# A change to a kernel

A Trainium2 kernel in raw Bass. Each change is traced through the code before it is run; then its result is given, and at the end why.

## The inputs

From the reference program:

~~~python
D_MODEL = 1024
BATCH = 1
SEQ = 256
DEPTH = 2
HEAD_DIM = 64
N_MIXERS = 4
GROUP_HEADS = D_MODEL // HEAD_DIM // N_MIXERS
GROUP_WIDTH = GROUP_HEADS * HEAD_DIM
MIX_WIDTH = N_MIXERS * GROUP_WIDTH
MLA_Q_RANK = 256
MLA_KV_RANK = 128
MLA_NOPE = 64
MLA_ROPE = 32
MLA_V = HEAD_DIM
DIL_CONFIGS = ((128, 1), (512, 4), (2048, 16))
DIFF_QK = HEAD_DIM // 2
DIFF_V = HEAD_DIM
D_FF_DENSE = 2816
N_EXPERTS = 8
TOP_K = 2
D_FF_EXPERT = 3584
N_DENSE = (DEPTH + 1) // 2
N_MOE = DEPTH // 2
ROPE_THETA = 10000.0
NORM_EPS = 1e-6
BLOCK = 128
NEG_INF = -1e30
IN_SIZES = (MLA_Q_RANK, MLA_KV_RANK, MLA_ROPE,
            GROUP_WIDTH, GROUP_WIDTH, GROUP_WIDTH,
            GROUP_WIDTH, GROUP_WIDTH, GROUP_WIDTH, GROUP_HEADS,
            GROUP_WIDTH, GROUP_WIDTH, GROUP_WIDTH)
IN_WIDTH = 2724
kernel_name = 'hybrid_parallel_group_decoder'
_drawn_inputs = setup_inputs
def setup_inputs(seed: int = 0) -> dict:
    key = jax.random.key(seed)
    ks = jax.random.split(key, 24)
    gain = lambda k, shape: 1.0 + _normal(k, shape, 0.01)
    return {
        'x': _normal(ks[0], (BATCH, SEQ, D_MODEL), 1.0),
        'g_mix': gain(ks[1], (DEPTH, D_MODEL)),
        'w_in': _normal(ks[2], (DEPTH, D_MODEL, IN_WIDTH), D_MODEL ** -0.5),
        'b_forget': _normal(ks[3], (DEPTH, GROUP_HEADS), 0.1),
        'g_q_lat': gain(ks[4], (DEPTH, MLA_Q_RANK)),
        'g_kv_lat': gain(ks[5], (DEPTH, MLA_KV_RANK)),
        'w_uq': _normal(ks[6], (DEPTH, MLA_Q_RANK, GROUP_HEADS * (MLA_NOPE + MLA_ROPE)), MLA_Q_RANK ** -0.5),
        'w_ukv': _normal(ks[7], (DEPTH, MLA_KV_RANK, GROUP_HEADS * (MLA_NOPE + MLA_V)), MLA_KV_RANK ** -0.5),
        'lambda_q1': _normal(ks[8], (DEPTH, DIFF_QK), 0.1),
        'lambda_k1': _normal(ks[9], (DEPTH, DIFF_QK), 0.1),
        'lambda_q2': _normal(ks[10], (DEPTH, DIFF_QK), 0.1),
        'lambda_k2': _normal(ks[11], (DEPTH, DIFF_QK), 0.1),
        'g_diff_sub': gain(ks[12], (DEPTH, DIFF_V)),
        'w_out': _normal(ks[13], (DEPTH, MIX_WIDTH, D_MODEL), MIX_WIDTH ** -0.5),
        'g_ffn': gain(ks[14], (DEPTH, D_MODEL)),
        'w_ffn_gate': _normal(ks[15], (N_DENSE, D_MODEL, D_FF_DENSE), D_MODEL ** -0.5),
        'w_ffn_up': _normal(ks[16], (N_DENSE, D_MODEL, D_FF_DENSE), D_MODEL ** -0.5),
        'w_ffn_down': _normal(ks[17], (N_DENSE, D_FF_DENSE, D_MODEL), D_FF_DENSE ** -0.5),
        'w_router': _normal(ks[18], (N_MOE, D_MODEL, N_EXPERTS), D_MODEL ** -0.5),
        'w_exp_gate': _normal(ks[19], (N_MOE, N_EXPERTS, D_MODEL, D_FF_EXPERT), D_MODEL ** -0.5),
        'w_exp_up': _normal(ks[20], (N_MOE, N_EXPERTS, D_MODEL, D_FF_EXPERT), D_MODEL ** -0.5),
        'w_exp_down': _normal(ks[21], (N_MOE, N_EXPERTS, D_FF_EXPERT, D_MODEL), D_FF_EXPERT ** -0.5),
        'g_final': gain(ks[22], (D_MODEL,)),
    }
def setup_inputs(seed=0):
    import zlib
    import numpy as np
    out = dict(_drawn_inputs(seed))
    spreads = {}
    factors = {'g_mix': 3.965,
     'g_q_lat': 8.0,
     'g_kv_lat': 8.0,
     'g_diff_sub': 16.034,
     'g_final': 31.929,
     'g_ffn': 5.279}
    for name, (base, spread) in spreads.items():
        noise = np.random.default_rng([zlib.crc32(name.encode()), seed]).standard_normal(out[name].shape)
        drawn = base * np.exp(spread * noise) if base else spread * noise
        out[name] = jnp.asarray(drawn.astype(out[name].dtype))
    for name, factor in factors.items():
        out[name] = (out[name] * factor).astype(out[name].dtype)
    return out
~~~

## The kernel

This version passes the check below. Parts that the changes do not touch are left out, as marked.

~~~python
import math
from contextlib import ExitStack
import concourse.bass as bass
import numpy as np
from concourse import mybir
F32 = mybir.dt.float32
F32R = mybir.dt.float32r
I32 = mybir.dt.int32
U32 = mybir.dt.uint32
ALU = mybir.AluOpType
ACT = mybir.ActivationFunctionType
AX = mybir.AxisListType
P = 128
D_MODEL, SEQ, DEPTH = 1024, 256, 2
TILES = SEQ // P
KC = D_MODEL // P
HEADS, HEAD_DIM = 4, 64
# ... lines 18 to 22 left out
D_FF, D_FF_EXPERT, EXPERTS = 2816, 3584, 8
# ... lines 24 to 32 left out
NZ = len(Z_COLS)
RING = 7
SLOT = 4096
FW = 512
FF_STEPS = -(-D_FF // FW)
EX_STEPS = D_FF_EXPERT // FW
# ... lines 39 to 43 left out
JOBS = (("D", 0, 8, 0, 128), ("D", 1, 4, 0, 256), ("D", 1, 4, 4, 256), ("A", 0, 4, 0, 128),
# ... lines 45 to 48 left out
YCOL = {"A": 0, "B": GROUP, "C": 2 * GROUP, "D": 3 * GROUP}
D_JOBS = 3
PE_ORDER = """
Z.0.0 Z.0.1 Z.1 Z.2.0 Z.2.1 Z.3 Z.4.0 Z.4.1 Z.5 Z.6 Z.7 LT.0 LT.1 Z.8.0 Z.8.1 Z.9 LM.0 LM.1 Z.10 Z.11
QD.0 QD.1 Z.12.0 Z.12.1 Z.13 S.0 Z.14 S.1 Z.15 S.2 Z.16.0 T.0.0 Z.16.1 Z.17 T.1.0 V.0 QA.0 QA.1 Z.18 QA.2 QA.3 Z.19
S.3 T.2.0 V.1 Z.20.0 Z.20.1 Z.21 T.3.0 S.4 V.2 QB.0 QB.1 Z.22 CS Z.23 T.4.0 S.5 V.3 T.4.1 QC.0 QC.1 S.6 QC.2 T.5.0 QC.3
V.4 S.7 Y0.0 Y0.1 T.6.0 V.5 W.24 T.6.1 W.25 S.8 T.7.0 V.6 W.26 W.27 YB T.8.0 V.7 T.8.1 W.28.0 YC.0 W.29.0 V.8
W.30.0 W.31.0 YC.1 W.28.1 W.30.1 NT.0 W.29.1 NT.1 NT.2
# ... lines 57 to 66 stand in the diff
""".split()
DVE_END = ("X.0 X.1 N.0 NTe.0 X.2 hTl.0 NTe.1 NTe.2 X.3 hTl.1 hTl.2 NTe.3 hTl.3 N.1 N.2 N.3".split(),
           "X.0 X.1 N.0 NTe.0 X.2 NTe.1 NTe.2 HN.0.0 HN.0.1 RT.0 X.3 PL.0 NTe.3 RT.1 HN.1.0 PL.1 HN.1.1 N.1 XL.0 XL.1 N.2 N.3".split())
# ... lines 70 to 76 stand in the diff
""".split()
ACT_END = ("N.0 hTh.0 hTh.1 hTh.2 hTh.3 N.1 SQ.0 SQ.1 N.2 N.3".split(),
           "N.0 SQ.0 N.1 SQ.1 N.2 N.3 XH.0 XH.1".split())
W_UNITS = [(0, (6, 7)), (0, (0, 1)), (1, (6, 7)), (1, (0, 1)), (0, (2, 3)), (1, (2, 3)), (0, (4, 5)), (1, (4, 5))]
MIX_UNITS = 4 * NZ + len(W_UNITS)
def step_of(text):
    name, *at = text.split(".")
    return name, [int(n) for n in at]
# ... lines 85 to 93 left out
def spot(k, s):
    g, _, n, _, _ = JOBS[k]
# ... lines 96 to 98 left out
def head_blocks(k):
    g, _, n, _, nk = JOBS[k]
    heads = range(n) if g != "D" else range(0, n, 2)
    nh = len(heads)
    all_ = [(spot(k, s), kb, kb * nh + i) for kb in range(nk // P) for i, s in enumerate(heads)]
# ... lines 104 to 107 left out
def _constants():
# ... lines 109 to 111 left out
    parts = [
# ... lines 113 to 123 left out
    for half in (16, 32):
        inv = np.float32(10000.0) ** (-np.arange(half, dtype=np.float32) / np.float32(half))
        for t in range(TILES):
            ang = (np.arange(P, dtype=np.float32)[:, None] + P * t) * inv[None, :].astype(np.float32)
            parts += [(f"cos{half}_{t}", np.cos(ang)), (f"sin{half}_{t}", np.sin(ang)),
                      (f"nsin{half}_{t}", -np.sin(ang))]
    at = 0
    for name, a in parts:
        CONST[name] = (at, a.shape[1])
        at += a.shape[1]
    return np.ascontiguousarray(np.concatenate([a for _, a in parts], axis=1).astype(np.float32))
CONSTANTS = _constants()
ALL = slice(None)
def plan_chunks(w):
    chunks = []
    def rows(src):
        return src.rearrange("(c p) f -> p c f", p=P)
    for l in range(DEPTH):
        for c in range(NZ):
            a, b = Z_COLS[c]
            if c == 2:
                chunks.append([(0, (2, HEADS * QK_A), ALL, rows(w["w_uq"][l])),
                               (2 * HEADS * QK_A, (1, 2 * GROUP), ALL, rows(w["w_ukv"][l]))])
            if c == 2:
                chunks.append([(0, (KC, b - a + HEADS), slice(0, b - a), rows(w["w_in"][l][:, a:b])),
                               (0, (KC, b - a + HEADS), slice(b - a, None),
                                rows(w["w_in"][l][:, FCOL:FCOL + HEADS]))])
            else:
                chunks.append([(0, (KC, b - a), ALL, rows(w["w_in"][l][:, a:b]))])
        for h in range(2):
            chunks.append([(0, (KC, FW), ALL, rows(w["w_out"][l][:, h * FW:(h + 1) * FW]))])
        if l == 0:
            for kind, s in ff_order(FF_STEPS):
                a, b = s * FW, min((s + 1) * FW, D_FF)
                if kind == "d":
                    chunks.append([(0, ((b - a) // P, D_MODEL), ALL, rows(w["w_ffn_down"][0][a:b, :]))])
                else:
# ... lines 161 to 172 stand in the diff
    out = []
    for s in range(steps):
        out += [("g", s), ("u", s)]
        if s:
            out.append(("d", s - 1))
    return out + [("d", steps - 1)]
UNITS = 4
# ... lines 180 to 185 left out
L_CHUNKS = NZ + 1 + 2
FF_AT = L_CHUNKS
L1_AT = L_CHUNKS + 3 * FF_STEPS
EX_AT = L1_AT + L_CHUNKS
# ... lines 190 to 192 left out
EX_POS = {c: i for i, c in enumerate(ff_order(EX_STEPS))}
FF_POS = {c: FF_AT + i for i, c in enumerate(ff_order(FF_STEPS))}
# ... lines 195 to 203 left out
FF_UNIT = {c: FF_BASE + sum(ff_quarters(s) for _, s in ff_order(FF_STEPS)[:i]) for i, c in enumerate(ff_order(FF_STEPS))}
# ... lines 205 to 213 left out
def chunk_slot(n):
    return SLOT_OF[n] if n < EX_AT else EX_SLOTS[(n - EX_AT) % RING]
def units_through(n):
    if FF_AT <= n < L1_AT:
        kind, s = ff_order(FF_STEPS)[n - FF_AT]
# ... lines 219 to 222 left out
    return mixer_unit(l, 4 * NZ + max(j for j, u in enumerate(W_UNITS) if u[0] == int(name[1])) + 1)
def build(nc, w, out):
    chunks = plan_chunks(w)
    assert len(chunks) == EX_AT
    landed, fill = [], [0] * RING
    for n, loads in enumerate(chunks):
# ... lines 229 to 234 left out
    for c in range(EX_CHUNKS):
        fill[chunk_slot(EX_AT + c)] += 16
        landed_ex.append(fill[chunk_slot(EX_AT + c)])
    EX_LAND = 16 * EX_CHUNKS // RING
    with ExitStack() as ctx:
        def sb(name, shape, dt=F32):
            return ctx.enter_context(nc.sbuf_tensor(name, shape, dt))
        def sem(name):
            return ctx.enter_context(nc.semaphore(name))
        ps = ctx.enter_context(nc.psum_tensor("ps", [P, 8, 512], F32))
        mixer_mem = ExitStack()
        def mx(name, shape, dt=F32):
            return mixer_mem.enter_context(nc.sbuf_tensor(name, shape, dt))
        ring_a = sb("ring_a", [P, RING_A, SLOT])
        split = sb("split", [P, UNITS, 2, 1024], F32R)
# ... lines 250 to 255 left out
        const = sb("const", [P, CONSTANTS.shape[1]])
# ... lines 257 to 267 left out
        rstd = sb("rstd", [P, 6, TILES])
# ... lines 269 to 283 left out
        route = sb("route", [P, 4, TILES])
# ... lines 285 to 296 left out
        E = mx("E", [P, 2, 1024])
        pT = mx("pT", [P, 2, 8, P])
        qA = z[:, :, 0:HEADS * QK_A]
        latn = E[:, :, :].rearrange("p a b -> p (a b)")[:, 0:TILES * 384].rearrange("p (t n) -> p t n", t=TILES)
# ... lines 301 to 331 left out
        z0_in = [sem(f"z0_in{u}") for u in range(4)]
# ... lines 333 to 345 left out
        def per_layer(name):
            return [sem(f"{name}_{l}") for l in range(DEPTH)]
# ... lines 348 to 390 left out
        logit_ps, top_done, route_exp, chosen_done = sem("logit_ps"), sem("top_done"), sem("route_exp"), sem("chosen_done")
# ... lines 392 to 420 left out
        def bc(ap, axis, shape):
            return ap.unsqueeze(axis).to_broadcast(shape)
# ... lines 423 to 425 left out
        def mixer_part(l, j):
# ... lines 427 to 433 left out
            return n, ks, wid, slot_view(n, 0, (KC, wid))[:, ks[0]:ks[0] + 2, :]
        def slot_view(n, first, shape):
            a, b = shape
            return slot_buf(n)[:, first:first + a * b].rearrange("p (a b) -> p a b", a=a)
        def score_places(k):
            g, _, n, _, _ = JOBS[k]
            banks = ps[:, 2 if g == "D" else 4:6, :]
            return banks.rearrange("p a b -> p (a b)").rearrange("p (s n) -> p s n", s=n)
        def ex_unit(u, cols=1024):
            return split[:, u % UNITS, 0, 0:cols], split[:, u % UNITS, 1, 0:cols]
        def as_block(ap, n):
            return ap.rearrange("p (a b) -> p a b", a=n)
        def ff_parts(kind, s):
            n, nq = FF_POS[(kind, s)], ff_quarters(s)
            if kind == "d":
                w_c = slot_view(n, 0, (nq, D_MODEL))
                return [(FF_UNIT[(kind, s)] + q, w_c[:, q:q + 1, :]) for q in range(nq)]
            w_c = slot_view(n, 0, (KC, nq * P))
            return [(FF_UNIT[(kind, s)] + q, w_c[:, :, q * P:(q + 1) * P]) for q in range(nq)]
        def ex_part(c, u):
            return slot_buf(EX_AT + c)[:, u * 1024:(u + 1) * 1024]
# ... lines 455 to 464 left out
        def _(sp):
            def slot_free(n):
                k = chunk_slot(n)
                before = [m for m in range(min(n, EX_AT)) if chunk_slot(m) == k]
                l = 0 if n < L1_AT else 1
                if k >= RING_A and not any(m >= (FF_AT if l == 0 else EX_AT) for m in before):
                    sp.wait_ge(y_done[l], NJ)
                if before:
                    m = before[-1]
                    if m in (mixer_chunk(0, "LM"), mixer_chunk(1, "LM")):
                        sp.wait_ge(lm_ps[0 if m < FF_AT else 1], 2 * TILES)
                    else:
                        sp.wait_ge(lo_done, units_through(m))
            def load(n):
                slot_free(n)
                for first, shape, cols, src in chunks[n]:
                    sp.dma_start(slot_view(n, first, shape)[:, :, cols], src).then_inc(slot_in[chunk_slot(n)], 16)
            def load_x(t):
                sp.dma_start(x[:, t, :], w["x"][0].rearrange("(t p) d -> p t d", p=P)[:, t, :]).then_inc(x_in[t], 16)
            load_x(0)
            head = CONST["ident"][1]
            first = [(const[:, 0:head], w["const"][:, 0:head])]
            for name in ("g_mix", "g_ffn"):
                a = GAIN_AT[name]
                first.append((g_rows[a:a + DEPTH * KC, :], w[name].rearrange("l (c p) -> (l c) p", p=P)))
            for l in range(DEPTH):
                a = GAIN_AT["latent"] + 3 * l
                first += [(g_rows[a:a + 2, :], w["g_q_lat"][l].rearrange("(c p) -> c p", p=P)),
                          (g_rows[a + 2:a + 3, :], w["g_kv_lat"][l].rearrange("(c p) -> c p", p=P))]
# ... lines 494 to 506 stand in the diff
            for i, name in enumerate(("lambda_q1", "lambda_k1", "lambda_q2", "lambda_k2")):
                small.append((lam_in[:, i, :, :].rearrange("p l n -> p (l n)"),
                              w[name].rearrange("l n -> (l n)").partition_broadcast(P)))
# ... lines 510 to 516 stand in the diff
            down_w = w["w_exp_down"].rearrange("l e (q p) d -> p (l e q) d", p=P)
            FQ = D_FF_EXPERT // P
            def expert_chunk(i, e, c):
                n = EX_AT + c
                if c < RING:
                    slot_free(n)
                sp.wait_ge(lo_done, i * EX_UNITS + (EX_BASE + 4 * (c - RING + 1)))
                kind, s = ff_order(EX_STEPS)[c % EX_CHUNKS]
                if kind == "d":
                    dst = slot_view(n, 0, (4, D_MODEL))
                    src = down_w[:, bass.ds(e * FQ + 4 * s, 4), :]
                else:
                    dst = slot_view(n, 0, (KC, FW))
                    src = (gate_w if kind == "g" else up_w)[:, bass.ds(e * KC, KC), s * FW:(s + 1) * FW]
                sp.dma_start(dst, src).then_inc(slot_in[chunk_slot(n)], 16)
            def expert_items(first):
                with sp.Fori(first, first + EXPERTS - 1) as i:
                    for c in range(1, EX_CHUNKS):
                        expert_chunk(i, i - first, c)
                    expert_chunk(i, i - first + 1, EX_CHUNKS)
                last = first + EXPERTS - 1
                for c in range(1, EX_CHUNKS):
                    expert_chunk(last, EXPERTS - 1, c)
            def store(r):
                for t in range(TILES):
                    sp.wait_ge(out_ready, r * TILES + t + 1)
                    sp.dma_start(out[0].rearrange("(t p) d -> p t d", p=P)[:, t, :], hn[:, t, :]).then_inc(stored, 16)
            expert_chunk(0, 0, 0)
            expert_items(0)
            sp.wait_ge(count_done, 1)
            count = sp.value_load(most_i[0:1, 0:1], min_val=0, max_val=SEQ)
            store(0)
            sp.wait_ge(stored, 16 * TILES)
            for r in range(1, ROUNDS):
                with sp.If(count > r * SLOTS):
                    expert_chunk(r * EXPERTS - 1, 0, EX_CHUNKS)
                    expert_items(r * EXPERTS)
                    store(r)
                    sp.wait_ge(stored, 16 * TILES * (r + 1))
        @block.gpsimd
        def _(pool):
# ... lines 558 to 562 left out
            def rsqrt_mean(dst, src, n, width, signal):
                link(pool.tensor_scalar(dst, src, 1.0 / n, EPS, ALU.mult, ALU.add))
                pool.tensor_tensor(dst, dst, half_neg[:, 0:width], ALU.pow).then_inc(signal, 1)
            def norm(n):
                for t in range(TILES):
                    pool.wait_ge(sq_done, TILES * n + t + 1)
                    rsqrt_mean(rstd[:, n, t:t + 1], sumsq[:, n, t:t + 1], D_MODEL, 1, rstd_done)
            def rope_b_tile(l, t):
                shape = [P, 2 * HEADS, HEAD_DIM // 2]
# ... lines 572 to 574 left out
                for i in range(2):
                    pool.tensor_tensor(a[:, :, i, :], v[:, :, i, :], bc(cst(f"cos32_{t}"), 1, shape), ALU.mult)
                pool.tensor_tensor(b[:, :, 0, :], v[:, :, 1, :], bc(cst(f"nsin32_{t}"), 1, shape), ALU.mult)
                link(pool.tensor_tensor(b[:, :, 1, :], v[:, :, 0, :], bc(cst(f"sin32_{t}"), 1, shape), ALU.mult))
# ... lines 579 to 670 left out
        def _(act):
# ... lines 672 to 686 left out
            def mixer_high(l, j):
                v = mixer_unit(l, j)
                n, _, wid, src = mixer_part(l, j)
                if n == 0:
                    act.wait_ge(z0_in[j], 16)
# ... lines 692 to 696 left out
            def mixer(l):
                def z_chunk(c, t):
# ... lines 699 to 705 left out
                    rms = rstd[:, 2 * l, t:t + 1]
                    if c == 2:
                        act.activation(z[:, t, FCOL:FCOL + HEADS], ps[:, t, b - a:b - a + HEADS], ACT.Copy, scale=rms)
                    if c == NZ - 1:
                        act.activation(kC[:, t, :, 0:HEAD_DIM], as_block(ps[:, t, 0:GROUP], HEADS), ACT.Copy,
                                       scale=rms).then_inc(aug_done[l], 1)
                        a += GROUP
                    first = Z_COLS[c][0]
                    act.activation(z[:, t, a:b], ps[:, t, a - first:b - first], ACT.Copy,
                                   scale=rms).then_inc(z_done[l], 1)
                def exps(k):
                    act.wait_ge(max_done[l], k + 1)
                    _, _, n, _, nk = JOBS[k]
                    for s in range(n):
                        e = E[:, k % 2, s * nk:(s + 1) * nk]
                        ins = act.activation(e, e, ACT.Exp, bias=neg_max[:, k, s:s + 1],
# ... lines 722 to 728 left out
                def y_high(n):
# ... lines 730 to 738 left out
                    elif step == "Y0":
                        act.activation(yTs[:, 0, 6:8, tok], src[:, 0:2], ACT.Copy, scale=g_sub[:, l:l + 1])
# ... lines 741 to 743 left out
                def latent_products(step, t):
                    if step == "LMq":
# ... lines 746 to 753 left out
                for text in ACT_START[l] + ACT_ORDER:
                    step, at = step_of(text)
                    if step == "H":
# ... lines 757 to 765 left out
                    elif step == "E":
                        z_chunk(at[0], at[1])
                    elif step == "LAM" and l == 0:
                        act.wait_ge(lam_sum, 1)
                        act.activation(lam_s[:, :, :], lam_s[:, :, :], ACT.Exp).then_inc(lam_exp, 1)
                    elif step in ("LMq", "LMk"):
                        latent_products(step, at[0])
                    elif step == "FX":
                        act.wait_ge(f_in[l], 1)
                        link(act.activation(fg[:, 3], fg[:, 2], ACT.Exp))
# ... lines 776 to 782 left out
                for text in ACT_END[l]:
# ... lines 784 to 792 left out
                    elif step == "N":
                        expert_chunk(0, 0, at[0], at[0] + 1)
            def dense_chunk(kind, s, first=0, last=4):
# ... lines 796 to 798 left out
                for v, src in ff_parts(kind, s)[first:last]:
                    if v >= UNITS:
                        act.wait_ge(unit_done, v + 1 - UNITS)
                    dst = ex_unit(v, src.shape[1] * src.shape[2])[0]
                    act.activation(as_block(dst, src.shape[1]), src, ACT.Copy).then_inc(hi_done, 1)
            def expert_chunk(i, c, first=0, last=4):
                if first == 0:
                    act.wait_ge(slot_in[chunk_slot(EX_AT + c)],
                                i * EX_LAND + (landed_ex[c % EX_CHUNKS] + (c // EX_CHUNKS) * EX_LAND))
                for u in range(first, last):
                    v = EX_BASE + 4 * c + u
                    act.wait_ge(unit_done, i * EX_UNITS + (v + 1 - UNITS))
                    act.activation(ex_unit(v)[0], ex_part(c, u), ACT.Copy).then_inc(hi_done, 1)
            def high(n, b, src):
                t, half = tile_half(n, b)
                act.activation(hTs[:, 0, 4 * half:4 * half + 4, t * P:(t + 1) * P], src, ACT.Copy).then_inc(hTh_done, 1)
            def high_hT(n, b):
                t, half = tile_half(n, b)
# ... lines 817 to 823 stand in the diff
                    for what, j in after.get(n, ()):
                        nq = ff_quarters(j)
                        if what == "silu":
                            act.wait_ge(ff_gd, j + 1)
                            act.activation(ff_act[:, 0:nq * SEQ], ff_act[:, 0:nq * SEQ], ACT.Silu).then_inc(ff_sd, 1)
                        elif what == "parts":
                            act.wait_ge(ff_ad, j + 1)
                            if j:
                                act.wait_ge(unit_done, FF_UNIT[("d", j - 1)] + ff_quarters(j - 1))
                            act.activation(acts[:, 0, 0:nq * SEQ], ff_act[:, 0:nq * SEQ], ACT.Copy).then_inc(ff_ah, 1)
            def silu(n):
# ... lines 835 to 842 left out
                               ACT.Copy).then_inc(acth_done, 1)
            def first_high(half):
                if half:
                    act.wait_ge(xg_ps, 1)
                else:
                    act.wait_ge(first_ps, 1)
                at = slice(4 * half, 4 * half + 4)
                act.activation(xgTs[0][:, 0, at], xg_bank()[:, at], ACT.Copy).then_inc(xgh_done if half else first_h, 1)
            def token_high(i):
                act.wait_ge(xg_ps, i + 1)
                act.activation(xgTs[i % 2][:, 0], xg_bank(), ACT.Copy).then_inc(xgh_done, 1)
            def put_out(i, h):
                if h == 0:
                    act.wait_ge(unit_done, (i + 1) * EX_UNITS + EX_BASE)
                    act.wait_ge(meta_in, 16 * ROUNDS)
                    if i == LAST_ITEM + 1:
                        act.wait_ge(stored, 16 * TILES)
                    elif scatters_before(i):
                        act.wait_ge(scattered, 16 * scatters_before(i))
                act.activation(ex_out[:, xcols(h)], ps[:, 2 + h, :], ACT.Copy, scale=gate_of(i)).then_inc(eo_done, 1)
            def expert_items(first):
                after = tasks(EX_STEPS)
                last = first + EXPERTS - 1
                for i in range(first, last + 1):
                    for c in range(1, EX_CHUNKS):
                        if c == 1 and i > first:
                            expert_chunk(i, c, 0, 1)
                            put_out(i - 1, 1)
                            expert_chunk(i, c, 1, 4)
                        elif c == EX_CHUNKS - 1:
                            expert_chunk(i, c, 0, 1)
                            act_high(i * EX_STEPS + EX_STEPS - 1)
                            expert_chunk(i, c, 1, 4)
                        else:
                            expert_chunk(i, c)
                        for what, j in after.get(c, ()):
                            if what == "silu":
                                silu(i * EX_STEPS + j)
                            elif what == "parts" and j < EX_STEPS - 1:
                                act_high(i * EX_STEPS + j)
                        if c == TURN_AT + 1 and i < last:
                            token_high(i + 1)
                    if i < last:
                        expert_chunk(i, EX_CHUNKS)
                    put_out(i, 0)
                if last != LAST_ITEM:
                    put_out(last, 1)
            def final_squares(n):
                for t in range(TILES):
                    if n == 2 * DEPTH:
                        act.wait_ge(x_done, 2 * (n - 1) + t + 1)
                    else:
# ... lines 895 to 900 stand in the diff
                    dense_ff()
            act.wait_ge(top_done, 1)
            for t in range(TILES):
                act.activation(route[:, 1, t:t + 1], route[:, 0, t:t + 1], ACT.Exp, scale=rstd[:, 3, t:t + 1]).then_inc(route_exp, 1)
            expert_items(0)
            final_squares(2 * DEPTH)
            act.wait_ge(count_done, 1)
            count = act.value_load(most_i[0:1, 0:1], min_val=0, max_val=SEQ)
            for r in range(1, ROUNDS):
                with act.If(count > r * SLOTS):
                    expert_chunk(r * EXPERTS, 0)
                    token_high(r * EXPERTS)
                    expert_items(r * EXPERTS)
                    final_squares(2 * DEPTH + r)
        @block.vector
        def _(dve):
# ... lines 917 to 921 left out
            def turned(n, b):
# ... lines 923 to 928 left out
            def token_rows(t, h):
                dve.wait_ge(grow_in, 16)
                dve.wait_ge(rstd_done, TILES * 3 + t + 1)
                dve.scalar_tensor_tensor(hn[:, t, xcols(h)], x[:, t, xcols(h)], rstd[:, 3, t:t + 1], g_row[:, xcols(h)],
                                         ALU.mult, ALU.mult).then_inc(hn_done, 1)
            def mixer_low(l, j):
                v = mixer_unit(l, j)
                _, _, wid, src = mixer_part(l, j)
# ... lines 937 to 939 left out
            def rope(v, n, half, t):
                a = tmp_a[:, 0:n * 2 * half].rearrange("p (h i d) -> p h i d", h=n, i=2)
                b = tmp_b[:, 0:n * 2 * half].rearrange("p (h i d) -> p h i d", h=n, i=2)
                for i in range(2):
                    dve.tensor_tensor(a[:, :, i, :], v[:, :, i, :],
                                      bc(cst(f"cos{half}_{t}"), 1, [P, n, half]), ALU.mult)
                dve.tensor_tensor(b[:, :, 0, :], v[:, :, 1, :],
                                  bc(cst(f"nsin{half}_{t}"), 1, [P, n, half]), ALU.mult)
                link(dve.tensor_tensor(b[:, :, 1, :], v[:, :, 0, :],
                                       bc(cst(f"sin{half}_{t}"), 1, [P, n, half]), ALU.mult))
                return dve.tensor_tensor(v, a, b, ALU.add)
            def mixer(l):
# ... lines 952 to 954 left out
                def latents():
                    dve.wait_ge(z_done[l], 2)
                    for t in range(TILES):
                        for i, (a, n) in enumerate(((CQ, Q_RANK), (CKV, KV_RANK))):
# ... lines 959 to 991 left out
                def mask(k):
                    g, t, n, _, nk = JOBS[k]
                    dve.wait_ge(s_ps[l], k + 1)
                    m = cst("dilated" if g == "B" else "causal")[:, SEQ - nk:]
                    e = E[:, k % 2, 0:n * nk].rearrange("p (s n) -> p s n", s=n)
# ... lines 997 to 1001 left out
                def combine(k):
                    _, _, n, _, nk = JOBS[k]
# ... lines 1004 to 1009 left out
                    e = E[:, k % 2, 0:n * nk].rearrange("p (m i r n) -> p m i r n", m=2, i=2, n=nk)
# ... lines 1011 to 1018 left out
                def output(k):
                    g, t, n, s0, _ = JOBS[k]
# ... lines 1021 to 1023 left out
                    dst = y[:, t, c0:c0 + nh * HEAD_DIM]
                    dve.wait_ge(pv_ps[l], k + 1)
                    if g == "D":
                        r = row_inv[:, k, 0:n].rearrange("p (m i r) -> p m i r", m=2, i=2)[:, :, 0, :]
                        ins = dve.tensor_tensor(dst.rearrange("p (r m d) -> p r m d", m=2, d=HEAD_DIM),
                                                o.rearrange("p (r m d) -> p r m d", m=2, d=HEAD_DIM),
                                                bc(r.rearrange("p m r -> p r m"), 3, [P, n // 4, 2, HEAD_DIM]), ALU.mult)
                    elif g == "B":
                        ins = dve.tensor_tensor(dst.rearrange("p (b a d) -> p a b d", a=2, b=2),
# ... lines 1033 to 1035 left out
                    else:
                        ins = dve.tensor_tensor(dst.rearrange("p (h d) -> p h d", h=nh),
# ... lines 1038 to 1092 left out
                    ins.then_inc(x_done if h else x_half[l], 1)
                yd = y[:, :, 3 * GROUP:].rearrange("p t (h d) -> p t h d", h=HEADS)
                ropes = [0]
                for text in DVE_START[l] + DVE_ORDER:
                    step, at = step_of(text)
                    if step == "L":
                        mixer_low(l, at[0])
                    elif step == "turned":
# ... lines 1101 to 1107 stand in the diff
                        dve.tensor_copy(empty_i[:, :], cst("empty")).then_inc(empty_done, 1)
                    elif step == "LAT":
                        latents()
                    elif step == "LAMB" and l == 0:
                        lambdas()
                    elif step == "LTe":
                        latents_turned(at[0])
                    elif step == "RD":
                        rope_d(at[0])
                    elif step == "RA":
                        rope_a(at[0])
                    elif step in ("QDe", "QBe"):
# ... lines 1120 to 1122 left out
                    elif step == "FG":
# ... lines 1124 to 1145 left out
                for text in DVE_END[l]:
# ... lines 1147 to 1149 left out
                    elif step == "NTe":
                        turned(2 * l + 1, at[0])
                    elif step == "hTl":
# ... lines 1153 to 1163 left out
                    elif step == "N":
                        expert_chunk(0, 0, at[0], at[0] + 1)
            def low(dst, src, high, signal):
                dve.tensor_tensor(dst, src, high.bitcast(F32), ALU.subtract).then_inc(signal, 1)
            def dense_chunk(kind, s, first=0, last=4):
                for v, src in ff_parts(kind, s)[first:last]:
                    n = src.shape[1]
                    high, lo = ex_unit(v, n * src.shape[2])
                    dve.wait_ge(hi_done, v + 1)
                    low(as_block(lo, n), src, as_block(high, n), lo_done)
            def expert_chunk(i, c, first=0, last=4):
                for u in range(first, last):
                    v = EX_BASE + 4 * c + u
                    high, lo = ex_unit(v)
                    dve.wait_ge(hi_done, i * EX_UNITS + (v + 1))
                    low(lo, ex_part(c, u), high, lo_done)
            def low_hT(n, b):
                t, half = tile_half(n, b)
                dve.wait_ge(hTh_done, 4 * n + b + 1)
                at = (slice(4 * half, 4 * half + 4), slice(t * P, (t + 1) * P))
                low(hTs[:, 1, at[0], at[1]], hT[:, at[0], at[1]], hTs[:, 0, at[0], at[1]], hTl_done)
            def dense_ff():
                dve.wait_ge(rstd_done, TILES * 2)
# ... lines 1187 to 1193 stand in the diff
                    for what, j in after.get(n, ()):
                        nq = ff_quarters(j)
                        if what == "silu":
                            if j == 0:
                                dve.wait_ge(r_ps, 1)
                                link(dve.tensor_copy(r_row, ps[:, 7, 0:SEQ]))
                            dve.wait_ge(unit_done, FF_UNIT[("g", j)] + nq)
# ... lines 1201 to 1205 left out
                        elif what == "act":
# ... lines 1207 to 1211 left out
                        elif what == "parts":
# ... lines 1213 to 1217 left out
                for t in range(TILES):
                    for h in range(2):
# ... lines 1220 to 1223 left out
                        ins = dve.scalar_tensor_tensor(x[:, t, xcols(h)], ps[:, 4 + 2 * t + h, :], rstd[:, 1, t:t + 1],
# ... lines 1225 to 1239 left out
            def slot_facts():
                dve.tensor_tensor(route[:, 0, :], top[:, :, 1], top[:, :, 0], ALU.subtract).then_inc(top_done, 1)
                dve.tensor_tensor(hot[:, 1], chosen[:, :, :], hot[:, 0], ALU.subtract)
                for j in range(2):
                    ins = dve.scalar_tensor_tensor(slots[:, j], place[:, :, :], float(EXPERTS),
                                                   bc(cst("iota8_m8"), 1, [P, TILES, EXPERTS]), ALU.mult, ALU.add)
                link(ins)
                for j in range(2):
                    ins = dve.tensor_tensor(slots[:, j], slots[:, j], hot[:, j], ALU.mult)
                link(ins)
                link(dve.tensor_reduce(slot_f[:, :, :], slots[:, :, :, :], AX.X, ALU.add))
                dve.tensor_copy(slot_i[:, :, :], slot_f[:, :, :])
                for j in range(2):
                    for k in range(2):
                        dve.tensor_copy(facts[:, j, :, k], cst("token"))
                dve.wait_ge(route_exp, TILES)
                link(dve.tensor_scalar(route[:, 2, :], route[:, 1, :], 1.0, None, ALU.add))
                gates = facts[:, :, :, 2].bitcast(F32)
                link(dve.reciprocal(gates[:, 0, :], route[:, 2, :]))
                dve.tensor_tensor(gates[:, 1, :], route[:, 1, :], gates[:, 0, :], ALU.mult).then_inc(slots_done, 1)
            def count_tokens():
                dve.wait_ge(count_ps, 1)
                link(dve.tensor_reduce(most[:, :], ps[:, 2, 0:EXPERTS], AX.X, ALU.max))
                dve.tensor_copy(most_i[:, :], most[:, :]).then_inc(count_done, 1)
# ... lines 1264 to 1291 left out
            def expert_items(first):
                after = tasks(EX_STEPS)
                last = first + EXPERTS - 1
                for i in range(first, last + 1):
                    for c in range(1, EX_CHUNKS):
                        now = dict((what, i * EX_STEPS + j) for what, j in after.get(c, ()) if what != "silu")
                        if c == EX_CHUNKS - 1:
                            expert_chunk(i, c, 0, 1)
                            act_low(i * EX_STEPS + EX_STEPS - 1)
# ... lines 1301 to 1306 stand in the diff
                        if "parts" in now:
                            act_low(now["parts"])
                        if c == TURN_AT + 2 and i < last:
                            token_low(i + 1)
                        if c == TURN_AT and i == LAST_ITEM:
                            back_rows()
                    if i < last:
                        expert_chunk(i, EX_CHUNKS)
# ... lines 1315 to 1324 left out
            def final_rows(n):
                dve.wait_ge(grow_in, 32)
                for t in range(TILES):
                    dve.wait_ge(rstd_done, TILES * n + t + 1)
                    dve.scalar_tensor_tensor(hn[:, t, :], x[:, t, :], rstd[:, n, t:t + 1], g_row[:, :],
# ... lines 1330 to 1346 left out
            dve.wait_ge(g_done, 1)
            for l in range(DEPTH):
                a = GAIN_AT["g_diff_sub"] + l
                ins = dve.tensor_scalar(g_sub[:, l:l + 1], g_cols[:, a:a + 1], 1.0 - (0.8 - 0.6 * math.exp(-0.3 * l)), None,
                                        ALU.mult)
            ins.then_inc(g_done, 1)
            for l in range(DEPTH):
# ... lines 1354 to 1361 stand in the diff
            dve.wait_ge(count_done, 1)
            count = dve.value_load(most_i[0:1, 0:1], min_val=0, max_val=SEQ)
            for r in range(1, ROUNDS):
                with dve.If(count > r * SLOTS):
                    expert_chunk(r * EXPERTS, 0)
                    token_low(r * EXPERTS)
                    expert_items(r * EXPERTS)
                    final_rows(2 * DEPTH + r)
        @block.tensor
        def _(pe):
# ... lines 1372 to 1390 left out
            def three(dst, a, b, first, last):
                for i, (ia, ib) in enumerate(((0, 0), (0, 1), (1, 0))):
                    ins = pe.matmul(dst, a[ia], b[ib], start=(first and i == 0), stop=(last and i == 2))
                return ins
            def mixer(l):
# ... lines 1396 to 1399 left out
                def mixer_parts(j):
                    v = mixer_unit(l, j)
                    _, ks, wid, _ = mixer_part(l, j)
                    pe.wait_ge(lo_done, v + 1)
                    return ks, wid, [as_block(p, 2) for p in ex_unit(v, 2 * wid)]
                def z_unit(j, tiles=range(TILES)):
                    c, u = divmod(j, 4)
                    ks, wid, parts = mixer_parts(j)
# ... lines 1408 to 1410 left out
                    for t in tiles:
# ... lines 1412 to 1417 left out
                        for i, k in enumerate(ks):
                            ins = three(ps[:, t, 0:wid], [hTs[:, p, k, t * P:(t + 1) * P] for p in range(2)],
                                        [p[:, i, :] for p in parts], k == 0, k == KC - 1)
# ... lines 1421 to 1424 left out
                def w_unit(j, tiles=range(TILES)):
                    h, _ = W_UNITS[j - 4 * NZ]
                    ks, _, parts = mixer_parts(j)
# ... lines 1428 to 1434 left out
                    for t in tiles:
                        if j >= MIX_UNITS - 2:
                            pe.wait_ge(bt_done[l], BATCH["YC"][t] + 1)
                        ins = y_times_w(h, t, ks, parts)
# ... lines 1439 to 1449 left out
                def y_times_w(h, t, ks, parts):
                    for i, k in enumerate(ks):
                        ins = three(ps[:, W_BANK[h][t], :], [yTs[:, p, k, t * P:(t + 1) * P] for p in range(2)],
                                    [p[:, i, :] for p in parts], k == Y_FIRST[0], k == 5)
# ... lines 1454 to 1476 left out
                def transposed(k, b):
                    g, _, _, _, nk = JOBS[k]
# ... lines 1479 to 1486 left out
                    for i, (s, kb, _) in enumerate(head_blocks(k)[b]):
                        ins = pe.transpose(ps[:, 7, i * P:(i + 1) * P],
                                           E[:, k % 2, s * nk + kb * P:s * nk + (kb + 1) * P], ident)
                    ins.then_inc(pt_ps[l], 1)
                def times_values(k):
                    g, _, n, s0, nk = JOBS[k]
# ... lines 1493 to 1509 left out
                for text in PE_ORDER + PE_END[l]:
# ... lines 1511 to 1530 left out
                    elif step == "LM":
# ... lines 1532 to 1534 left out
                        w_uq = slot_view(n, 0, (2, HEADS * QK_A))
                        w_ukv = slot_view(n, 2 * HEADS * QK_A, (1, 2 * GROUP))
# ... lines 1537 to 1579 left out
                    elif step in ("Y0", "YC"):
# ... lines 1581 to 1587 left out
                        for c, k in enumerate(Y_COLS[step]):
                            ins = pe.transpose(bank[:, c * P:(c + 1) * P], y[:, t, k * P:(k + 1) * P], ident)
                        ins.then_inc(bt_ps[l], 1)
                    elif step == "YB":
                        pe.wait_ge(y_done[l], 7)
                        bank = batch(BATCH["YB"][0])
                        for c, k in enumerate(Y_REST):
# ... lines 1595 to 1604 left out
            def dense_ff():
                pe.wait_ge(hTl_done, 7)
                def down(q, t, h, parts, first, last):
                    a = q * SEQ + t * P
                    return three(ps[:, 4 + 2 * t + h, :], [acts[:, i, a:a + P] for i in range(2)],
                                 [p[:, xcols(h)] for p in parts], first, last)
                def last_down(nq):
                    units = []
                    for q in range(nq):
                        v = FF_UNIT[("d", FF_STEPS - 1)] + q
                        pe.wait_ge(lo_done, v + 1)
                        units.append(ex_unit(v))
                    for t in range(TILES):
                        for h in range(2):
                            for q, parts in enumerate(units):
                                ins = down(q, t, h, parts, False, q == nq - 1)
# ... lines 1621 to 1624 left out
                for kind, s in ff_order(FF_STEPS):
# ... lines 1626 to 1632 left out
                    if (kind, s) == ("d", FF_STEPS - 1):
                        last_down(nq)
                        continue
                    for q in range(nq):
# ... lines 1637 to 1643 left out
                        parts = ex_unit(v)
                        if kind == "d":
                            for t in range(TILES):
                                for h in range(2):
                                    ins = down(q, t, h, parts, s == 0 and q == 0, False)
                        else:
                            first = 0 if kind == "g" else 2
                            dst = ps[:, first + q // 2, (q % 2) * SEQ:(q % 2 + 1) * SEQ]
                            for k in range(KC):
                                if (kind, s, q, k) == ("g", 0, 0, 4):
                                    pe.wait_ge(hTl_done, 8)
                                ins = three(dst, [p[:, k * P:(k + 1) * P] for p in parts],
# ... lines 1656 to 1693 left out
            def product(i, kind, j):
# ... lines 1695 to 1697 left out
                for u in range(4):
                    if (n, kind, u) == (0, "g", 2):
                        pe.wait_ge(xgT_done, 1)
                    parts = unit(i, EX_POS[(kind, j)], u)
                    for k in range(2):
                        ins = three(ps[:, bank, :], [xgTs[i % 2][:, h, 2 * u + k, :] for h in range(2)],
                                    [p[:, k * FW:(k + 1) * FW] for p in parts],
# ... lines 1705 to 1713 left out
            def down(i, j, quarters):
# ... lines 1715 to 1720 left out
                for q in quarters:
                    parts = unit(i, EX_POS[("d", j)], q)
                    for h in range(2):
                        ins = three(ps[:, 2 + h, :], [ex_actTs[n % 2][:, p, q, :] for p in range(2)],
                                    [p[:, xcols(h)] for p in parts],
                                    j == 0 and q == 0, j == EX_STEPS - 1 and q == 3)
                    ins.then_inc(unit_done, 1)
            def expert_items(first):
                after = tasks(EX_STEPS)
                last = first + EXPERTS - 1
                for i in range(first, last + 1):
# ... lines 1732 to 1735 left out
                    for c, (kind, s) in enumerate(ff_order(EX_STEPS)):
                        if c == TURN_AT and i < last:
# ... lines 1738 to 1746 left out
                        for what, j in after.get(c, ()):
                            if what == "act" and j < EX_STEPS - 1:
# ... lines 1749 to 1781 left out
def kernel(**inputs):
# ... lines 1783 to 1787 left out
    w = {n: nc.dram_tensor(f"in_{n}", a.shape, F32, kind="ExternalInput").ap() for n, a in arrays.items()}
# ... lines 1789 to 1793 left out
~~~

## The check

Each version is built for the chip and then run in the instruction-level simulator with its race detector on. The run must end, and the outputs must be finite and agree with the reference within bounds. A version can fail by a data race, a semaphore race, a deadlock, NaN or inf, wrong values, a read of memory that it has not written, or a refusal by the build. The simulator fills memory that was never written with NaN and refuses most reads of bytes that still belong to an earlier tile.

## Change 1, to the kernel above

~~~diff
--- before.py
+++ after.py
@@ -57,10 +57,10 @@
 """.split()
 PE_END = ("W.31.1 NT.3".split(),
           "LG.0.0 LG.0.1 W.31.1 LG.1.0 RK.0 NT.3 LG.1.1 RK.1 XG.0 XG.1".split())
-DVE_START = ("turned.0 turned.1 L.0 hTl.0 turned.2 hTl.1 turned.3 L.1 hTl.2 hTl.3 L.2 L.3 LAMS".split(),
+DVE_START = ("turned.0 turned.1 L.0 hTl.0 turned.2 hTl.1 turned.3 L.1 hTl.2 hTl.3 L.2 L.3".split(),
              "turned.0 turned.1 hTl.0 turned.2 hTl.1 turned.3 hTl.2 hTl.3 L.2 L.3".split())
 DVE_ORDER = """
-L.4 L.5 L.6 L.7 EMPTY LAT L.8 L.9 LAMB LTe.0 LTe.1 L.10 L.11 RD.0 RD.1 L.12 L.13 RA.0 RA.1 QDe.0 QDe.1 FG L.14 L.15
+L.4 L.5 L.6 L.7 EMPTY LAT LAMS L.8 L.9 LTe.0 LTe.1 L.10 L.11 LAMB RD.0 RD.1 L.12 L.13 RA.0 RA.1 QDe.0 QDe.1 FG L.14 L.15
 M.0 L.16 M.1 C.0 L.17 F2 C.1 L.18 M.2 L.19 O.0 QAe.0 QAe.1 QAe.2 QAe.3 C.2 L.20 L.21 M.3 O.1 L.22 L.23 M.4 QBe.0 O.2 QBe.1 CSe
 L.24 L.25 ND I.3 M.5 O.3 QCe.0 QCe.1 M.6 QCe.2 QCe.3 I.4 O.4 YL.0 YL.1 L.26 L.27 M.7 I.5 O.5 M.8 I.6 O.6 L.28 L.29 YL.2
 I.7 O.7 L.30 L.31 YL.3 I.8 O.8 YL.4
@@ -70,7 +70,7 @@
 ACT_START = ("H.0 hTh.0 hTh.1 H.1 hTh.2 H.2 hTh.3 SQ.0 SQ.1 H.3".split(),
              "H.0 H.1 hTh.0 hTh.1 hTh.2 H.2 hTh.3 SQ.0 SQ.1 H.3".split())
 ACT_ORDER = """
-H.4 E.0.0 H.5 E.0.1 H.6 H.7 LAM H.8 H.9 E.1.0 E.1.1 H.10 H.11 LMq.0 LMk.0 LMq.1 H.12 LMk.1 H.13 E.2.0 E.2.1 H.14 H.15 FX
+H.4 E.0.0 H.5 E.0.1 H.6 H.7 H.8 H.9 LAM E.1.0 E.1.1 H.10 H.11 LMq.0 LMk.0 LMq.1 H.12 LMk.1 H.13 E.2.0 E.2.1 H.14 H.15 FX
 H.16 H.17 X.0 E.3.0 E.3.1 X.1 P.0.0 H.18 H.19 P.1.0 X.2 H.20 H.21 E.4.0 E.4.1 P.2.0 X.3 H.22 H.23 P.3.0 X.4 H.24 H.25
 E.5.0 E.5.1 P.4.0 P.4.1 X.5 H.26 H.27 P.5.0 X.6 YH.0 YH.1 P.6.0 P.6.1 X.7 P.7.0 X.8 H.28 H.29 YH.2 P.8.0 P.8.1 H.30 H.31
 YH.3 YH.4
@@ -161,12 +161,12 @@
                     src = w["w_ffn_gate"] if kind == "g" else w["w_ffn_up"]
                     chunks.append([(0, (KC, b - a), ALL, rows(src[0][:, a:b]))])
     return chunks
-def tasks(steps):
+def tasks(steps, last=2):
     order = ff_order(steps)
     out = {}
     for j in range(steps):
         at = order.index(("u", j))
-        for what, n in (("silu", at), ("act", at + 1), ("parts", at + 2)):
+        for what, n in (("silu", at), ("act", at + 1), ("parts", at + (2 if j < steps - 1 else last))):
             out.setdefault(min(n, len(order) - 1), []).append((what, j))
     return out
 def ff_order(steps):
@@ -494,13 +494,13 @@
             a = GAIN_AT["g_diff_sub"]
             first += [(g_rows[a:a + DEPTH, h * HEAD_DIM:(h + 1) * HEAD_DIM], w["g_diff_sub"]) for h in range(2)]
             assert 16 * len(first) == FIRST_IN
-            for dst, src in first:
+            for i, (dst, src) in enumerate(first):
                 sp.dma_start(dst, src).then_inc(first_in, 16)
-            load_x(1)
-            (_, shape, _, src), = chunks[0]
-            for u in range(4):
-                sp.dma_start(slot_view(0, 0, shape)[:, 2 * u:2 * u + 2, :], src[:, 2 * u:2 * u + 2, :]).then_inc(z0_in[u], 16)
+                if i == 0:
+                    load_x(1)
+            load(1)
             sp.dma_start(const[:, head:], w["const"][:, head:]).then_inc(const_in, 16)
+            load(2)
             small = [(w_r[:, :, :], w["w_router"][0].rearrange("(c p) e -> p c e", p=P)),
                      (b_f[:, :, :].rearrange("p l h -> p (l h)"),
                       w["b_forget"].rearrange("l h -> (l h)").partition_broadcast(P))]
@@ -510,7 +510,7 @@
             assert 16 * len(small) == SMALL_IN
             for dst, src in small:
                 sp.dma_start(dst, src).then_inc(small_in, 16)
-            for n in range(1, EX_AT):
+            for n in range(3, EX_AT):
                 load(n)
             gate_w = w["w_exp_gate"].rearrange("l e (c p) f -> p (l e c) f", p=P)
             up_w = w["w_exp_up"].rearrange("l e (c p) f -> p (l e c) f", p=P)
@@ -817,7 +817,7 @@
                 act.wait_ge(hT_done, 4 * n + b + 1)
                 high(n, b, hT[:, 4 * half:4 * half + 4, t * P:(t + 1) * P])
             def dense_ff():
-                after = tasks(FF_STEPS)
+                after = tasks(FF_STEPS, 1)
                 for n, (kind, s) in enumerate(ff_order(FF_STEPS)):
                     if n:
                         dense_chunk(kind, s)
@@ -895,6 +895,9 @@
                         act.wait_ge(x_back[t], 16 * (n - 2 * DEPTH + 1))
                         act.wait_ge(scattered, 16 * scatters_before(ITEMS))
                     squares(n, t)
+            (_, shape, _, src), = chunks[0]
+            for u in range(4):
+                act.dma_start(slot_view(0, 0, shape)[:, 2 * u:2 * u + 2, :], src[:, 2 * u:2 * u + 2, :]).then_inc(z0_in[u], 16)
             for l in range(DEPTH):
                 mixer(l)
                 if l == 0:
@@ -1101,7 +1104,7 @@
                         turned(2 * l, at[0])
                     elif step == "hTl":
                         low_hT(2 * l, at[0])
-                    elif step == "LAMS":
+                    elif step == "LAMS" and l == 0:
                         lambda_sums()
                     elif step == "EMPTY" and l == 0:
                         dve.wait_ge(const_in, 16)
@@ -1187,7 +1190,7 @@
                 for t in range(TILES):
                     ins = dve.tensor_scalar(r_wide[:, t, :], ones, rstd[:, 1, t:t + 1], None, ALU.mult)
                 ins.then_inc(r_cast, 1)
-                after = tasks(FF_STEPS)
+                after = tasks(FF_STEPS, 1)
                 for n, (kind, s) in enumerate(ff_order(FF_STEPS)):
                     if n:
                         dense_chunk(kind, s)
@@ -1301,6 +1304,9 @@
                             expert_chunk(i, c, 1, 4)
                             continue
                         expert_chunk(i, c, 0, 3)
+                        if (i, c) == (0, 1):
+                            slot_facts()
+                            count_tokens()
                         if "act" in now:
                             act_times(now["act"])
                         expert_chunk(i, c, 3, 4)
@@ -1354,8 +1360,6 @@
                 mixer(l)
                 if l == 0:
                     dense_ff()
-            slot_facts()
-            count_tokens()
             expert_items(0)
             add_last()
             final_rows(2 * DEPTH)
~~~

### Trace

1. The hunks in order.
   - DVE_START/DVE_ORDER: `LAMS` moves from the end of the layer 0 start list to after `LAT`; `LAMB` moves to after `L.11`. Touches lam_in, lam_s, `lam_sum`, `lam_exp`, small_in.
   - ACT_ORDER: `LAM` moves from after `H.7` to after `H.9`.
   - `tasks(steps, last=2)`: the last step's "parts" index becomes a parameter.
   - SP: `load_x(1)` goes after the first constant DMA; the four chunk 0 DMAs leave SP; `load(1)` precedes the second const DMA and `load(2)` follows it; the later loop starts at 3.
   - ACT and DVE `dense_ff`: `tasks(FF_STEPS, 1)`.
   - ACT: issues the four chunk 0 DMAs, `z0_in[u]` += 16, ahead of `mixer(0)`.
   - DVE mixer: `LAMS` runs only for l == 0.
   - DVE `expert_items`: `slot_facts()` and `count_tokens()` run at (i, c) == (0, 1), after `expert_chunk(i, c, 0, 3)`.
   - DVE main: the two calls ahead of `expert_items(0)` are removed. Touches `top_done`, `route_exp`, `slots_done`, `count_ps`, `count_done`.

2. Lambda chain. Can the three engines block one another? DVE runs LAT, which waits `z_done[l]` ≥ 2; ACT supplies that at `E.0.0` and `E.0.1`, before LAM. DVE then runs LAMS and L.8. ACT runs H.8 and H.9, then LAM, which does `act.wait_ge(lam_sum, 1)`. H.9 needs an earlier unit freed by PE, which needs units DVE has already lowered by L.7. LAMB sits after L.11. L.10 and L.11 need H.10 and H.11, which follow LAM on ACT, and LAM needs only LAMS. No cycle is visible. The body of `lambda_sums` and its scratch buffers are left out.

3. The l == 0 guard. The layer 1 lists now contain LAMS through DVE_ORDER. The line `elif step == "LAMS" and l == 0:` skips it there, so `lam_sum` is not incremented twice; LAM and LAMB carry the same guard.

4. SP reordering. In `plan_chunks`, chunk 0 is Z 0, chunk 1 is Z 1, and chunk 2 is the latent weight pair. Does `load(1)` or `load(2)` block SP before `const_in` or `small_in`? `slot_free` waits only if the slot was used before or if k ≥ RING_A. SLOT_OF is left out, so the slots of these three chunks cannot be read; distinct slots below RING_A need no wait. The loop `range(3, EX_AT)` then covers every remaining chunk exactly once.

5. Chunk 0 on ACT. Each of the four DMAs writes two k-rows of slot 0 and increments its own `z0_in[u]` by 16. The consumer is `act.wait_ge(z0_in[j], 16)` in `mixer_high`, one semaphore per transfer, so no other DMA can satisfy it. The Trainium skill's DMA page gives a DMA issued from ACT as HWDGE, and a plain fp32 load is legal there. The tuple unpacks because chunk 0 holds one load. ACT issues these before any wait of `mixer(0)`.

6. Dense tasks with last = 1. FF_STEPS = ceil(2816/512) = 6, so the order holds 18 entries: u5 at 15, d4 at 16, d5 at 17. "act" for j = 5 stays at 16; "parts" for j = 5 moves from 17 to 16, appended after "act". On ACT at n = 16, `dense_chunk("d", 4)` comes first, then the wait `ff_ad` ≥ 6 and the wait on `unit_done` through d4. PE's d4 needs the d4 high parts (already issued on ACT), the d4 low parts (DVE's own n = 16 chunk, issued before its tasks) and the j = 4 activations. None needs d5, so ACT and DVE get past this point. The `unit_done` wait keeps acts from being overwritten before d4 has read it. For steps j < 5 the index is still at + 2.

7. The moved router work on DVE. What does DVE need to reach it? In the new code, with first = 0, i = 0 and c = 1, the branch for c == EX_CHUNKS - 1 is not taken (EX_STEPS = 7, so the order has 21 chunks). The sequence is `expert_chunk(0, 1, 0, 3)` and then `slot_facts()`. The first unit has v = EX_BASE + 4·1 + 0, and the wait is `dve.wait_ge(hi_done, i * EX_UNITS + (v + 1))`, so `hi_done` ≥ EX_BASE + 5.

8. Who raises `hi_done` to EX_BASE + 5? Each unit made by ACT adds one. Before its main expert section, ACT runs the mixers, dense_ff and, in `ACT_END[1]`, `N.0 N.1 N.2 N.3`, each calling `expert_chunk(0, 0, at[0], at[0] + 1)`. That covers chunk 0 only, leaving `hi_done` at EX_BASE + 4 by the unit numbering. `XH.0` and `XH.1` appear to be `first_high`, which increments `first_h` and `xgh_done`. Chunk 1 is first converted inside ACT's `expert_items(0)`, at `if c == 1 and i > first` (false) and then the plain `expert_chunk(i, c)`.

9. What stands before that on ACT? The unchanged main program has `act.wait_ge(top_done, 1)`, then two Exp activations on `route[:, 0]` that increment `route_exp`, then `expert_items(0)`. The semaphore `top_done` is incremented in `slot_facts` by its first instruction, `...ALU.subtract).then_inc(top_done, 1)`. That instruction also writes the `route[:, 0, :]` that ACT reads, so it is the producer the wait guards.

10. Closing the loop. ACT stands at `top_done` ≥ 1 with `hi_done` at EX_BASE + 4. DVE stands at `hi_done` ≥ EX_BASE + 5, with `slot_facts` behind that wait. Could another engine break it? `hi_done` counts ACT's high parts in every printed increment. A second `top_done` increment on an unseen line would let ACT read `route[:, 0]` before its write, and no printed line shows one. The overview page of the Trainium skill says each engine has its own instruction stream, synchronised through semaphores; neither stream can skip its wait. The order before the change had `slot_facts()` ahead of `expert_items(0)` on DVE, where `top_done` needed no chunk 1 unit. The move to after three units of chunk 1 inverts the dependence.

11. Could it be only a slow path? ACT's wait is unconditional and precedes all of chunk 1; DVE's is unconditional for u = 0. PE waits for the low parts of chunk 1, and SP's ring loads stall after it. It happens on every schedule.

12. The other end of the moved code. `count_tokens` follows and waits `count_ps`, but it is never reached. Later rounds have first ≥ 8, so (0, 1) does not recur.

13. Weighing. Steps 2 to 6 show no certain fault in the printed lines, with `lambda_sums` and SLOT_OF unseen. Steps 7 to 10 give a certain cycle: ACT awaits `top_done` from DVE, while DVE awaits the first chunk 1 high part from ACT. The forecast is a deadlock at the entry to the expert phase, before any output is stored.

Verdict before the run: it deadlocks (chance of passing: 3 in 100).

### Result

The version deadlocked.

~~~text
DeadlockException: Deadlock detected!
simulate(): machine quiescent with 54 timeline(s) still parked — deadlock:
  core 0 I-12802: parked on SemWait { wait: SyncWait { sync_type: semaphore, id: 195, ant_name: Some("lo_done"), wait_mode: sem_ge_imm, wait_value: Some(135), wait_reg: None }, receive_overhead_ns: 29 }
  core 0 I-1282
~~~

## Trying a fix

Steps 7 to 10 found it. The cut message's `lo_done` wait for 135 is likely PE's for chunk 1's first low part, `EX_BASE` likely being 130. A repair can raise `top_done` before chunk 1; moving only its producer keeps the remaining router work late.

~~~diff
--- before.py
+++ after.py
@@ -1242,5 +1242,4 @@
                 dve.tensor_scalar(sel[:, t, :], cst("iota1"), place[:, t, 0:1], None, ALU.is_equal).then_inc(sel_done, 1)
             def slot_facts():
-                dve.tensor_tensor(route[:, 0, :], top[:, :, 1], top[:, :, 0], ALU.subtract).then_inc(top_done, 1)
                 dve.tensor_tensor(hot[:, 1], chosen[:, :, :], hot[:, 0], ALU.subtract)
                 for j in range(2):
@@ -1361,4 +1360,5 @@
                 if l == 0:
                     dense_ff()
+            dve.tensor_tensor(route[:, 0, :], top[:, :, 1], top[:, :, 0], ALU.subtract).then_inc(top_done, 1)
             expert_items(0)
             add_last()
~~~

DVE raises `top_done` straight after `mixer(1)`, as it did originally, so ACT passes its wait, raises `route_exp` and reaches chunk 1. The later `slot_facts` then finds `route_exp` raised. `count_tokens` reads bank 2 before DVE lowers chunk 1's last unit, hence before PE's first `down` can overwrite it. The remaining risk is a buffer or semaphore on left-out lines that relied on the whole router block preceding chunk 1; this seems small. Chance of passing: 88 in 100.

The patched version passed the check.

The run confirms that raising `top_done` ahead of DVE's `expert_items(0)` ends the deadlock; the patched version was not run on a chip. The patch cures the fault and gives up only the late place of the subtraction; the rest of `slot_facts()` stays late. ACT's wait and its two Exps could instead move after its third chunk 1 unit. The 130, PE as waiter and the bank 2 ordering rest on left-out lines.

## Why change 1 failed

The rule that decides the case is that each engine runs its own stream in order and meets the others only through semaphores, as step 10 says. Before the change, `slot_facts()` ran ahead of DVE's `expert_items(0)`, which protected ACT's wait. The skill's page on debugging hangs lists an unsatisfiable set of semaphore waits as a usual cause, so a chip would hang too (not run).

The trace in hindsight. The forecast was right, and steps 7 to 10 decided it; step 11's remark that PE waits for the low parts of chunk 1 fits the message. Step 4 left SLOT_OF open, step 2 left the body of `lambda_sums`, and step 8 guessed that `XH` runs `first_high`. The patched version keeps the reordered loads, the lambda moves, the dense task change and most of the late router work, so the simulator accepts them there; it settles nothing about the chip.

To carry over. When a block that raises a semaphore is moved later on one engine, past waits for another engine's work, check that the other engine's wait on that semaphore does not stand ahead of the very work now awaited.
